# A change to a kernel

A Trainium2 kernel in raw Bass. Each change is traced through the code before it is run; then its result is given, and at the end why.

## The inputs

From the reference program:

~~~python
D_MODEL = 1024
BATCH = 1
SEQ = 512
DEPTH = 2
CHUNK = 64
MEM_LEN = 256
Q_BLOCK = 128
RMS_EPS = 1e-6
NEG_INF = -1e30
FOX_HEAD_DIM = 64
FOX_HEADS = (D_MODEL // 2) // FOX_HEAD_DIM
DIFF_QK_DIM = 64
DIFF_V_DIM = 2 * DIFF_QK_DIM
DIFF_HEADS = (D_MODEL // 2) // DIFF_V_DIM
ATTN_IN_WIDTH = 3 * FOX_HEADS * FOX_HEAD_DIM + FOX_HEADS + DIFF_HEADS * (4 * DIFF_QK_DIM + DIFF_V_DIM)
MLSTM_HEADS = 4
MLSTM_V_DIM = D_MODEL // MLSTM_HEADS
MLSTM_QK_DIM = MLSTM_V_DIM // 2
MLSTM_CONV = 4
MLSTM_IN_WIDTH = 2 * MLSTM_HEADS * MLSTM_QK_DIM + 2 * MLSTM_HEADS * MLSTM_V_DIM + 2 * MLSTM_HEADS
XATTN_HEADS = 4
XATTN_HEAD_DIM = D_MODEL // XATTN_HEADS
D_FF = 256 * math.ceil(8 * D_MODEL / 3 / 256)
FFN_CONV = 3
N_EVEN = (DEPTH + 1) // 2
N_ODD = DEPTH // 2
DEPTH_2 = 1
A_WIDTH = D_MODEL // 2
A_HEAD = 64
A_HEADS = A_WIDTH // A_HEAD
A_DECAY_RANK = 64
A_ICLR_RANK = 64
A_GATE_RANK = 128
GN_EPS = 64e-5
B_WIDTH = D_MODEL // 2
B_BLOCKS = 8
B_BLOCK = B_WIDTH // B_BLOCKS
def setup_inputs(seed=0):
    out = dict(first_inputs(seed))
    for name, value in second_inputs(seed + 1).items():
        if name != "x":
            out[name + "_2"] = value
    return out
def setup_inputs(seed=0):
    import zlib
    import numpy as np
    out = dict(_drawn_inputs(seed))
    spreads = {}
    factors = {'xattn_norm': 8.0,
     'mem_norm': 3.641,
     'diff_lk1': 4.104,
     'diff_lq2': 4.137,
     'mlstm_b_i': 62.53,
     'mlstm_head_norm': 3.059,
     'w2_2': 2.888,
     'a0_2': 3.747,
     'lnx_g_2': 8.0,
     'lnx_b_2': 18.074,
     'b_rgate_2': 26.23,
     'b_igate_2': 6.768,
     'b_rg_2': 8.49,
     'b_re_2': 10.85,
     'g_final_2': 9.606,
     'conv_b_2': 2.695,
     'g_ffn_2': 2.857,
     'b_ada_f_2': 3.122}
    for name, (base, spread) in spreads.items():
        noise = np.random.default_rng([zlib.crc32(name.encode()), seed]).standard_normal(out[name].shape)
        drawn = base * np.exp(spread * noise) if base else spread * noise
        out[name] = __import__('jax').numpy.asarray(drawn.astype(out[name].dtype))
    for name, factor in factors.items():
        out[name] = (out[name] * factor).astype(out[name].dtype)
    return out
~~~

## The kernel

This version passes the check below. Parts that the changes do not touch are left out, as marked.

~~~python
import math
from contextlib import ExitStack
import concourse.bass as bass
import numpy as np
from concourse import mybir
ACT = mybir.ActivationFunctionType
ALU = mybir.AluOpType
AX = mybir.AxisListType
F32 = mybir.dt.float32
F32R = mybir.dt.float32r
I32 = mybir.dt.int32
P = 128
T = 512
D = 1024
KT = D // P
TT = T // P
# ... lines 17 to 26 left out
FOX_PAIRS = 4
DIFF_HEADS = 4
FOX_HEADS = 8
# ... lines 30 to 38 left out
MOE_TILES = EXPERTS + MORE
# ... lines 40 to 72 left out
    def did(self, ins):
        self.n += 1
        return ins.then_inc(self.sem, 1)
    def wait(self):
        self.eng.wait_ge(self.sem, self.base + self.n)
class Core:
# ... lines 79 to 85 left out
        self.mix, self.mix_r = two_names(nc, ctx, "mix", [P, KT, T])
        self.memn = sb("memn", [P, KT, MEM])
        self.square = sb("square", [P, 2, T])
        self.std = sb("std", [P, T])
        self.rstd = sb("rstd", [P, T])
# ... lines 91 to 106 left out
        self.bank = [ctx.enter_context(nc.psum_tensor(f"bank{b}", [P, 512], F32)) for b in range(8)]
# ... lines 108 to 114 left out
    def clear(self, numbers):
        numbers = sorted(numbers)
        first = numbers[0]
        for a, b in zip(numbers, numbers[1:] + [None]):
            if b != a + 1:
                self.nc.gpsimd.sem_clear(range(first, a + 1))
                first = b
# ... lines 122 to 145 left out
class Norm:
    def __init__(self, g, ctx, gain, shift=None, out=None, lo=None):
        nc = g.nc
        self.g, self.gain, self.shift, self.bank = g, gain, shift, g.bank[7]
# ... lines 150 to 163 left out
    def scalar_squares(self, act):
        g = self.g
        for k in range(KT):
            if k >= 2:
                act.wait_ge(self.summed, k - 1)
            g.nc.scalar.activation(g.square[:, k % 2, :], g.x[:, k, :], ACT.Square).then_inc(self.squared, 1)
    def scalar_rest(self, act):
# ... lines 171 to 173 left out
        if self.lo is not None:
            for k in range(KT):
                act.wait_ge(self.scaled, k + 1)
                g.nc.scalar.activation(self.split[k].hi, self.lo[:, k, :], ACT.Copy).then_inc(self.rounded, 1)
# ... lines 178 to 188 left out
    def vector(self, dve):
        g = self.g
        dve.wait_ge(self.std_ready, 1)
        g.nc.vector.reciprocal(g.rstd[:, :], g.std[:, :]).then_inc(self.rstd_ready, 1)
        dve.wait_ge(self.rstd_ready, 1)
        if self.lo is not None:
            for k in range(KT):
                g.nc.vector.scalar_tensor_tensor(self.lo[:, k, :], g.x[:, k, :], self.gain[:, k:k + 1], g.rstd[:, :],
                                                 ALU.mult, ALU.mult).then_inc(self.scaled, 1)
                if k % 2:
                    dve.wait_ge(self.rounded, k)
                    g.nc.vector.tensor_tensor(self.split[k - 1].lo, self.lo[:, k - 1, :], self.split[k - 1].hi,
                                              ALU.subtract).then_inc(self.split_dve, 1)
# ... lines 202 to 205 left out
    def gpsimd(self, pool):
        for k in range(1, KT, 2):
            pool.wait_ge(self.rounded, k + 1)
            self.g.nc.gpsimd.tensor_tensor(self.split[k].lo, self.lo[:, k, :], self.split[k].hi, ALU.subtract).then_inc(self.split_pool, 1)
# ... lines 210 to 233 left out
def stage_setup(g, coming):
    nc = g.nc
    with ExitStack() as ctx:
# ... lines 237 to 274 left out
        def _(act):
            act.wait_ge(mem_in, 16)
            for k in range(KT):
                if k >= 2:
                    act.wait_ge(summed, k - 1)
                nc.scalar.activation(g.square[:, k % 2, 0:MEM], g.memn[:, k, :], ACT.Square).then_inc(squared, 1)
# ... lines 281 to 294 left out
        def _(dve):
# ... lines 296 to 301 left out
            own.did(nc.vector.reciprocal(g.rstd[:, 0:MEM], g.std[:, 0:MEM]))
            own.wait()
            for k in range(KT):
                own.did(nc.vector.tensor_tensor(g.memn[:, k, :], g.memn[:, k, :], g.rstd[:, 0:MEM], ALU.mult))
            dve.wait_ge(dots_exp, 1)
            own.did(nc.vector.scalar_tensor_tensor(g.neg_lam[:, :], lam[:, 1:2], -LAMBDA_INIT, lam[:, 0:1],
                                                   ALU.add, ALU.subtract))
def stage_dense_residual(g, units, coming, src, gate=None, modulation=False):
# ... lines 310 to 312 left out
    with ExitStack() as ctx:
# ... lines 314 to 320 left out
        def steps(eng, step, cut=0):
            def alone(i):
                for b in range(2):
                    step(i, b, 2 * i + b, slice(2 * i + b, 2 * i + b + 1), i < cut or (i == cut and b == 0))
# ... lines 325 to 345 left out
        def _(act):
            if beside:
                beside.scalar(act)
            def step(i, b, k, tile, early):
# ... lines 350 to 352 left out
                nc.scalar.activation(w[b].hi[:, :], units.rows(b, 0, D, 0, D), ACT.Copy).then_inc(w_rounded, 1)
                nc.scalar.activation(s[b].hi[:, :], src[:, tile, :].rearrange("p a n -> p (a n)"), ACT.Copy).then_inc(s_rounded, 1)
# ... lines 355 to 358 left out
        def _(pool):
            def step(i, b, k, tile, early):
                pool.wait_ge(w_rounded, k + 1)
                pool.sem_inc(passed, 1)
                nc.gpsimd.tensor_tensor(w[b].lo[:, :], units.rows(b, 0, D, 0, D), w[b].hi[:, :], ALU.subtract).then_inc(w_split, 1)
                pool.wait_ge(s_rounded, k + 1)
                pool.sem_inc(passed, 1)
                nc.gpsimd.tensor_tensor(s[b].lo[:, :], src[:, tile, :].rearrange("p a n -> p (a n)"), s[b].hi[:, :],
                                        ALU.subtract).then_inc(s_split, 1)
            steps(pool, step)
        @block.tensor
        def _(pe):
            def step(i, b, k, tile, early):
                first = isinstance(i, int) and k == 0
# ... lines 373 to 375 left out
                for m in range(KT):
                    mm = split_products(nc, g.bank[m][:, :], w[b].cut(m * P, (m + 1) * P), Split(s[b].hi[:, :], s[b].lo[:, :]), first, last)
# ... lines 378 to 386 left out
        def _(dve):
            if beside:
                beside.vector(dve)
            for m in range(KT):
                dve.wait_ge(done, m + 1)
                here = g.x[:, m, :]
                if gate is None:
                    nc.vector.tensor_tensor(here, g.bank[m][:, :], here, ALU.add).then_inc(read, 1)
                else:
# ... lines 396 to 402 stand in the diff
NLOG = len(LOGITS)
LOGITS_READ = {bank: n + 1 for n, (bank, _, _) in enumerate(LOGITS)}
PROJECTED = (3, 4, 5)
TURN_EVEN, TURN_ODD, VALUES, V_TURNED, HEAD_MEAN = 0, 1, 0, 1, 7
BLOCKS = (3, 2, 1, 0)
def stage_attention(g, units, coming):
    nc = g.nc
    units.begin()
# ... lines 411 to 417 stand in the diff
    with ExitStack() as ctx:
        sem, sb = g.stage(ctx, "attention")
        proj_done, q_ready, k_ready, vT_ready, vt_done, v_ready = (
            sem(n) for n in ("proj_done", "q_ready", "k_ready", "vT_ready", "vt_done", "v_ready"))
        logits_done, max_done, exp_done, p_ready = (sem(n) for n in ("logits_done", "max_done", "exp_done", "p_ready"))
        turned_done, turned_even, turned_odd = (sem(n) for n in ("turned_done", "turned_even", "turned_odd"))
        values_done, mixed, step = sem("values_done"), sem("mixed"), sem("step")
        gate_done, gate_read, gate_turned, gate_abs, gate_exp, log_ready, sums_done, sums_rounded, forget_ready = (
            sem(n) for n in ("gate_done", "gate_read", "gate_turned", "gate_abs", "gate_exp", "log_ready", "sums_done", "sums_rounded",
                             "forget_ready"))
        constants, masks_ready = sem("constants"), sem("masks_ready")
        head_squared, head_summed, head_std, head_rstd = (sem(n) for n in ("head_squared", "head_summed", "head_std", "head_rstd"))
# ... lines 430 to 438 left out
        sub_gain = sb("sub_gain", [P, 1])
        w_forget = Split(sb("forget_hi", [P, KT * FOX_HEADS], F32R)[:, :], sb("forget_lo", [P, KT * FOX_HEADS], F32R)[:, :])
        z = sb("z", [FOX_HEADS, T])
        gate = [sb(f"gate{j}", [P, TT * FOX_HEADS]) for j in range(5)]
        logs = sb("logs", [P, TT, K])
        later = sb("later", [P, T])
        F_r = sb("forget_sums", [K, T], F32R)
        heads = sb("heads", [K, FOX_HEADS])
        pick = sb("pick", [K, FOX_HEADS, P], F32R)
# ... lines 448 to 452 left out
        def _(sp):
            for u in range(2, UNITS):
                sp.wait_ge(proj_done, 3 * (u - 2) + 3)
                units.load(sp, u // 2, u % 2)
            sp.wait_ge(proj_done, 3 * UNITS)
            first_loads(sp, coming)
        @block.tensor
        def _(pe):
            def project(u, j):
                if j == 0:
                    pe.wait_ge(w_split, u + 1)
                if u > 0:
                    pe.wait_ge(exp_done, NLOG * (u - 1) + LOGITS_READ[PROJECTED[j]])
                for k in range(KT):
                    c = (k * 3 + j) * P
                    mm = split_products(nc, g.bank[PROJECTED[j]][:, :], w[u % 2].cut(c, c + P), xn[k], k == 0, k == KT - 1)
                mm.then_inc(proj_done, 1)
# ... lines 470 to 476 stand in the diff
                        pe.wait_ge(vT_ready, u + 1)
                    for n, (qb, c) in enumerate(one[2]):
                        keys = (qb + 1) * P
                        for bank, m, _ in (one, two):
                            half = slice(m * HALF, (m + 1) * HALF)
                            nc.tensor.matmul(g.bank[bank][:, c:c + keys], qT[half, qb * P:(qb + 1) * P], kT[half, 0:keys],
# ... lines 483 to 489 stand in the diff
                                                  (causal_r if u in FOX_UNITS else chunked_r)[:, :], start=False, stop=True)
                            if n == len(places) - 1:
                                mm.then_inc(logits_done, 1)
            def values(u):
                for turned in (turned_even, turned_odd):
                    pe.wait_ge(turned, groups[u + 1] // 2)
                for kb in range(TT):
                    for m in range(maps[u]):
                        own = slice(m * HALF, (m + 1) * HALF) if u in FOX_UNITS else slice(0, P)
                        mm = nc.tensor.matmul(g.bank[VALUES][own, kb * P:T], v[:, kb, own], probs_T[:, m, kb, kb * P:T],
# ... lines 500 to 506 left out
            def turn(u, m):
                if m == 0:
                    pe.wait_ge(mixed, u)
# ... lines 510 to 518 left out
            def head_mean(u):
                pe.wait_ge(head_squared, heads_before(u) + 1)
                if u + 1 < UNITS:
                    pe.wait_ge(exp_done, NLOG * (u + 1) + LOGITS_READ[HEAD_MEAN])
                nc.tensor.matmul(g.bank[HEAD_MEAN][:, :], g.mean_128[:, :], g.square[:, 0, :], start=True, stop=True)\
                  .then_inc(head_summed, 1)
            norm.tensor(pe)
            pe.wait_ge(forget_split, 1)
            for k in range(KT):
                norm.wait_tile(pe, k)
                mm = split_products(nc, g.bank[6][0:FOX_HEADS, :], w_forget.cut(k * FOX_HEADS, (k + 1) * FOX_HEADS), xn[k],
                                    k == 0, k == KT - 1)
            mm.then_inc(gate_done, 1)
            project(0, 0)
            pe.wait_ge(gate_read, 1)
            for t in range(TT):
                mm = nc.tensor.transpose(g.bank[7][:, t * FOX_HEADS:(t + 1) * FOX_HEADS], z[:, t * P:(t + 1) * P],
# ... lines 536 to 547 stand in the diff
                logits(u)
                if u > 0:
                    values(u - 1)
# ... lines 551 to 557 stand in the diff
                turn(u, 0)
                if more:
                    project(u + 1, 2)
# ... lines 561 to 567 stand in the diff
                units.wait(act, u // 2, u % 2)
                nc.scalar.activation(w[u % 2].hi, whole[u % 2], ACT.Copy).then_inc(w_rounded, 1)
            def read_queries(u):
                act.wait_ge(proj_done, 3 * u + 1)
                nc.scalar.activation(qT[:, :], g.bank[PROJECTED[0]][:, :], ACT.Copy, scale=scale).then_inc(q_ready, 1)
            def read_values(u):
                act.wait_ge(proj_done, 3 * u + 3)
                nc.scalar.activation(vT[:, :], g.bank[PROJECTED[2]][:, :], ACT.Copy).then_inc(vT_ready, 1)
            def exponentials(u):
                for j, (bank, m, places) in enumerate(LOGITS):
                    act.wait_ge(max_done, NLOG * u + j + 1)
                    for qb, c in places:
                        keys, n = (qb + 1) * P, 4 * m + qb
                        e = nc.scalar.activation(probs[:, m, qb, 0:keys], g.bank[bank][:, c:c + keys], ACT.Exp,
                                                 bias=neg_max[:, n:n + 1], accum_out=total[:, n:n + 1])
                    e.then_inc(exp_done, 1)
            def turned(u, m):
                for n, qb in ((0, 3), (2, 1)):
                    act.wait_ge(turned_done, groups[u] + 4 * m + n + 1)
                    nc.scalar.activation(probs_T[:, m, 0:qb + 1, qb * P:(qb + 1) * P],
                                         g.bank[TURN_EVEN][:, 0:(qb + 1) * P].rearrange("p (a b) -> p a b", b=P),
# ... lines 589 to 598 stand in the diff
            norm.scalar_squares(act)
            nc.scalar.activation(w_forget.hi, g.cols("w_forget", KT * FOX_HEADS), ACT.Copy).then_inc(forget_rounded, 1)
            round_weights(0)
            norm.scalar_rest(act)
            for t, t_r in ((g.ident, eye_r), (g.causal, causal_r), (g.chunked, chunked_r)):
                mask = nc.scalar.activation(t_r[:, :], t[:, :], ACT.Copy)
            mask.then_inc(masks_ready, 1)
            read_queries(0)
# ... lines 607 to 615 stand in the diff
                if u > 0:
# ... lines 617 to 623 stand in the diff
                turned(u, 0)
                if more:
                    read_values(u + 1)
# ... lines 627 to 633 stand in the diff
                pool.wait_ge(w_rounded, u + 1)
                pool.sem_inc(passed, 1)
                nc.gpsimd.tensor_tensor(w[u % 2].lo, whole[u % 2], w[u % 2].hi, ALU.subtract).then_inc(w_split, 1)
            nc.gpsimd.memset(later[:, P:T], 1.0).then_inc(constants, 1)
            nc.gpsimd.memset(logs[:, :, :], 0.0).then_inc(constants, 1)
            pool.wait_ge(forget_rounded, 1)
            nc.gpsimd.tensor_tensor(w_forget.lo, g.cols("w_forget", KT * FOX_HEADS), w_forget.hi, ALU.subtract).then_inc(forget_split, 1)
            rest(0)
            norm.gpsimd(pool)
            for u in range(1, UNITS):
                rest(u)
        @block.vector
        def _(dve):
            own = Own(dve, step)
            own.did(nc.vector.tensor_scalar(later[:, 0:P], g.causal_T[:, :], 0.0, None, ALU.is_equal))
            own.did(nc.vector.tensor_reduce(heads[:, :], g.ident[0:K, :].rearrange("p (a b) -> p b a", b=32)[:, 0:FOX_HEADS, :], AX.X, ALU.add))
            own.did(nc.vector.tensor_scalar(sub_gain[:, :], g.col("subln"), 1.0 - LAMBDA_INIT, None, ALU.mult))
            own.wait()
            own.did(nc.vector.tensor_scalar(pick[:, :, :], heads[:, :].unsqueeze(2).broadcast_to([K, FOX_HEADS, P]), -1.0, None, ALU.mult))
            norm.vector(dve)
            dve.wait_ge(gate_done, 1)
            nc.vector.tensor_scalar(z[:, :], g.bank[6][0:FOX_HEADS, :], g.col("fox_bf", rows=FOX_HEADS), None, ALU.add).then_inc(gate_read, 1)
            zt, e = gate[0], gate[1]
            dve.wait_ge(gate_turned, 1)
            own.did(nc.vector.tensor_copy(zt[:, :], g.bank[7][:, 0:TT * FOX_HEADS]))
# ... lines 659 to 661 left out
            dve.wait_ge(gate_exp, 1)
            log1p_half(dve, own, nc, e[:, :], *(t[:, :] for t in gate[2:5]))
            dve.wait_ge(constants, 2)
            by_head = lambda t: t[:, :].rearrange("p (a b) -> p a b", b=FOX_HEADS)
# ... lines 666 to 671 stand in the diff
            def maxima(u):
                for j, (bank, m, places) in enumerate(LOGITS):
                    dve.wait_ge(logits_done, NLOG * u + j + 1)
                    for qb, c in places:
                        keys, n = (qb + 1) * P, 4 * m + qb
                        r = nc.vector.tensor_reduce(neg_max[:, n:n + 1], g.bank[bank][:, c:c + keys], AX.X, ALU.max, negate=True)
                    r.then_inc(max_done, 1)
            def normalise(u):
# ... lines 680 to 682 left out
                if u in FOX_UNITS:
# ... lines 684 to 698 left out
                    nc.vector.tensor_copy(probs_T[:, m, 0:qb + 1, qb * P:(qb + 1) * P],
                                          g.bank[TURN_ODD][:, 0:(qb + 1) * P].rearrange("p (a b) -> p a b", b=P))\
                      .then_inc(turned_odd, 1)
            def head_norm(u):
# ... lines 703 to 726 stand in the diff
    HD = D // X_HEADS
    KEY, VALUE, QUERY = range(3)
    scale = HD ** -0.5
    with ExitStack() as ctx:
# ... lines 731 to 737 left out
        turned_done, pT_ready, values_done, mixed = (sem(n) for n in ("turned_done", "pT_ready", "values_done", "mixed"))
# ... lines 739 to 763 left out
        def _(pe):
            def keys_values(i, first=False):
# ... lines 766 to 772 left out
                if not first:
# ... lines 774 to 779 left out
            def queries(i, first=False):
                pe.wait_ge(w_split[QUERY], i + 1)
                for m in range(2):
                    for k in range(KT):
                        c = k * HD + m * P
                        if first and m == 0:
# ... lines 786 to 788 left out
            def step(i, later):
                pe.wait_ge(q_ready, 2 * i + 2)
                pe.wait_ge(k_ready, i + 1)
                pe.wait_ge(mixed, 2 * i + 1)
# ... lines 793 to 799 left out
                if later:
# ... lines 801 to 814 left out
            pe.sem_inc(mixed, 1)
            norm.tensor(pe)
            pe.wait_ge(mem_split, KT)
            keys_values(0, first=True)
            queries(0, first=True)
            heads(pe, step)
        @block.scalar
        def _(act):
            def round_weights(i, s):
                units.wait(act, i, s)
                nc.scalar.activation(w[s].hi, whole[s], ACT.Copy).then_inc(w_rounded[s], 1)
            def read_queries(i):
                for m in range(2):
                    act.wait_ge(proj_done, 4 * i + m + 3)
                    nc.scalar.activation(qT[:, m, :], g.bank[m][:, :], ACT.Copy, scale=scale).then_inc(q_ready, 1)
            def step(i, later):
# ... lines 831 to 843 left out
                for m in range(2):
                    act.wait_ge(values_done, 2 * i + m + 1)
                    nc.scalar.activation(g.mix[:, bass.ds(2 * i + m, 1), :], g.bank[4 + m][:, :], ACT.Copy).then_inc(mixed, 1)
            round_weights(0, KEY)
            for k in range(KT):
                act.wait_ge(mem_scaled, k + 1)
                nc.scalar.activation(mem[k].hi, mem_lo[:, k, :], ACT.Copy).then_inc(mem_rounded, 1)
# ... lines 851 to 859 left out
        def _(pool):
            def rest(i, s):
                pool.wait_ge(w_rounded[s], i + 1)
                pool.sem_inc(passed, 1)
                nc.gpsimd.tensor_tensor(w[s].lo, whole[s], w[s].hi, ALU.subtract).then_inc(w_split[s], 1)
# ... lines 865 to 871 left out
        def _(dve):
            def rest(i):
                dve.wait_ge(w_rounded[QUERY], i + 1)
                nc.vector.tensor_tensor(w[QUERY].lo, whole[QUERY], w[QUERY].hi, ALU.subtract).then_inc(w_split[QUERY], 1)
# ... lines 876 to 878 left out
            def read_values(i):
                dve.wait_ge(proj_done, 4 * i + 2)
                nc.vector.tensor_copy(v[:, :, :], g.bank[3][:, :].rearrange("p (a b) -> p a b", b=HD)).then_inc(v_ready, 1)
# ... lines 882 to 904 left out
            for k in range(KT):
                dve.wait_ge(mem_rounded, k + 1)
                nc.vector.tensor_tensor(mem[k].lo, mem_lo[:, k, :], mem[k].hi, ALU.subtract).then_inc(mem_split, 1)
# ... lines 908 to 912 left out
def stage_ffn_up(g, units, coming, layer, h):
# ... lines 914 to 916 left out
    with ExitStack() as ctx:
# ... lines 918 to 951 left out
        def _(act):
            act.sem_inc(h_done, 1)
            def round_weights(i, s):
                units.wait(act, i, s)
                nc.scalar.activation(w[s].hi, units.rows(s, 0, KT * W, 0, KT * W), ACT.Copy).then_inc(w_rounded, 1)
# ... lines 957 to 975 left out
        def _(pool):
            def rest(i, s):
                pool.wait_ge(w_rounded, 2 * i + s + 1)
                pool.sem_inc(passed, 1)
                nc.gpsimd.tensor_tensor(w[s].lo, units.rows(s, 0, KT * W, 0, KT * W), w[s].hi, ALU.subtract).then_inc(w_split, 1)
# ... lines 981 to 1003 left out
def stage_mlstm(g, units, coming):
# ... lines 1005 to 1008 left out
    with ExitStack() as ctx:
# ... lines 1010 to 1019 left out
        squared, mean_done, std_ready, mixed, step = (sem(n) for n in ("head_squared", "mean_done", "head_std", "mixed", "step"))
# ... lines 1021 to 1120 left out
        def _(act):
            act.sem_inc(mixed, 1)
            def round_weights(i, s):
                units.wait(act, i, s)
                nc.scalar.activation(w[s].hi, whole[s], ACT.Copy).then_inc(w_rounded[s], 1)
            norm.scalar_squares(act)
            nc.scalar.activation(w_gates.hi, g.cols("w_gates", KT * 2 * H), ACT.Copy).then_inc(gate_rounded, 1)
# ... lines 1128 to 1135 left out
            def head(i, later):
# ... lines 1137 to 1143 left out
                act.wait_ge(mixed, 2 * i + 1)
# ... lines 1145 to 1158 left out
                for j in range(2):
                    act.wait_ge(h_ready, 2 * i + j + 2)
                    nc.scalar.activation(sq[:, j, :], h[:, j, :], ACT.Square).then_inc(squared, 1)
# ... lines 1162 to 1167 left out
        def _(pool):
            def rest(i, s):
                pool.wait_ge(w_rounded[s], i + 1)
                pool.sem_inc(passed, 1)
                nc.gpsimd.tensor_tensor(w[s].lo, whole[s], w[s].hi, ALU.subtract).then_inc(w_split[s], 1)
            pool.wait_ge(gate_rounded, 1)
            nc.gpsimd.tensor_tensor(w_gates.lo, g.cols("w_gates", KT * 2 * H), w_gates.hi, ALU.subtract).then_inc(gate_split, 1)
# ... lines 1175 to 1182 left out
        def _(dve):
# ... lines 1184 to 1200 left out
            nc.vector.tensor_tensor(G[:, :], ig[:, :], F, ALU.subtract).then_inc(G_ready, 1)
# ... lines 1202 to 1204 left out
            nc.vector.scalar_tensor_tensor(z, top[:, :], -1.0, F, ALU.mult, ALU.subtract).then_inc(neg_m_ready, 1)
# ... lines 1206 to 1212 left out
            with dve.Fori(0, units.n) as i:
# ... lines 1214 to 1248 left out
                for j in range(2):
                    own.did(nc.vector.scalar_tensor_tensor(h[:, j, :], h[:, j, :], g.col_at("head_norm", 2 * i + j), g.rstd[:, :],
                                                           ALU.mult, ALU.mult))
                    own.wait()
                    nc.vector.tensor_tensor(g.mix[:, bass.ds(2 * i + j, 1), :], h[:, j, :], og[:, j, :], ALU.mult)\
                      .then_inc(mixed, 1)
# ... lines 1255 to 1308 left out
        g, own = self.g, Own(dve, self.step)
# ... lines 1310 to 1335 left out
def stage_recurrent_in(g, rec, units, coming):
# ... lines 1337 to 1339 left out
    with ExitStack() as ctx:
# ... lines 1341 to 1373 left out
        def _(act):
            def round_weights(i, s):
                units.wait(act, i, s)
                nc.scalar.activation(w[s].hi, whole[s], ACT.Copy).then_inc(w_rounded, 1)
# ... lines 1378 to 1380 left out
            for k in range(KT):
                act.wait_ge(norm.xn_ready, k + 1)
                nc.scalar.activation(xn[k].hi, g.xn[:, k, :], ACT.Copy).then_inc(x_rounded, 1)
# ... lines 1384 to 1402 left out
        def _(pool):
            def rest(i, s):
                pool.wait_ge(w_rounded, 2 * i + s + 1)
                pool.sem_inc(passed, 1)
                nc.gpsimd.tensor_tensor(w[s].lo, whole[s], w[s].hi, ALU.subtract).then_inc(w_split, 1)
# ... lines 1408 to 1411 left out
        def _(dve):
            nc.vector.tensor_scalar(rec.keep[:, :], g.cols("mu_rkv", 3 * AT), -1.0, 1.0, ALU.mult, ALU.add).then_inc(keep_ready, 1)
            norm.vector(dve)
            for k in range(KT):
                dve.wait_ge(x_rounded, k + 1)
                nc.vector.tensor_tensor(xn[k].lo, g.xn[:, k, :], xn[k].hi, ALU.subtract).then_inc(x_split, 1)
# ... lines 1418 to 1436 left out
def stage_low_rank(g, rec, units, coming):
# ... lines 1438 to 1440 left out
    RANK = (HALF, HALF, P)
    START = (0, HALF, P)
    with ExitStack() as ctx:
        sem, sb = g.stage(ctx, "low_rank")
        shifted, mixed, used, low_done, low_ready, up_done, up_read = (
            sem(n) for n in ("shifted", "mixed", "used", "low_done", "low_ready", "up_done", "up_read"))
        dx = g.mix
        mixes = sb("mixes", [P, 4, T])
        low = [sb(f"low{j}", [RANK[j], T]) for j in range(3)]
# ... lines 1450 to 1461 left out
        def _(dve):
            nc.vector.tensor_scalar(dx[:, :, 0:1], g.xn[:, :, 0:1], -1.0, None, ALU.mult).then_inc(shifted, 1)
            for k in range(KT):
                nc.vector.tensor_tensor(dx[:, k, 1:T], g.xn[:, k, 0:T - 1], g.xn[:, k, 1:T], ALU.subtract).then_inc(shifted, 1)
            for j in range(3):
                for k in range(KT):
# ... lines 1468 to 1472 left out
                    nc.vector.scalar_tensor_tensor(mixes[:, n % 4, :], dx[:, k, :], g.col("mu_wag", n), g.xn[:, k, :],
                                                   ALU.mult, ALU.add).then_inc(mixed, 1)
        @block.tensor
        def _(pe):
            units.wait(pe, 0, 0)
            units.wait(pe, 0, 1)
            for j in range(3):
                for k in range(KT):
                    pe.wait_ge(mixed, j * KT + k + 1)
# ... lines 1482 to 1491 left out
        def _(act):
            for j, f in enumerate((ACT.Tanh, ACT.Copy, ACT.Sigmoid)):
                act.wait_ge(used, (j + 1) * KT)
                nc.scalar.activation(low[j][:, :], g.bank[j][0:RANK[j], :], f).then_inc(low_ready, 1)
# ... lines 1496 to 1558 left out
def stage_rwkv_prepare(g, rec, rw):
    nc = g.nc
    with ExitStack() as ctx:
# ... lines 1562 to 1599 left out
        def _(act):
            for m in range(AT):
                act.wait_ge(kk_ready, m + 1)
                nc.scalar.activation(sq[:, m, :], kk[:, m, :], ACT.Square).then_inc(squared, 1)
# ... lines 1604 to 1611 left out
def stage_rwkv_chunks(g, rec, rw):
# ... lines 1613 to 1618 left out
    both = [slice(h * HALF, (h + 1) * HALF) for h in range(2)]
    with ExitStack() as ctx:
        sem, sb = g.stage(ctx, "chunks")
        S = [sb(f"S{p}", [P, PAIRS, C]) for p in TWO]
        flat = lambda t: t[:, :, :].rearrange("p a n -> p (a n)")
        places = [slot[:, :] for slot in g.ring.slots] + [flat(g.memn), flat(g.square), g.std[:, :], g.rstd[:, :],
                                                          sb("own", [P, 6 * UNIT])[:, :]]
# ... lines 1626 to 1664 left out
        def _(act):
            with act.Fori(0, ROUNDS) as i:
# ... lines 1667 to 1672 left out
                for p, w in enumerate(chunks):
                    act.wait_ge(w.pairs_done, 4 * i + 3)
                    nc.scalar.activation(w.bk.rearrange("p a b n -> p (a b n)"), g.bank[(2, 7)[p]][:, :], ACT.Copy).then_inc(w.tokens_read, 1)
                    act.wait_ge(w.pairs_done, 4 * i + 4)
                    nc.scalar.activation(w.vs, wide(3), ACT.Copy).then_inc(w.tokens_read, 1)
                for l in range(1, LEVELS):
                    for w in chunks:
                        act.wait_ge(w.w_done, LEVELS * i + l + 1)
                        nc.scalar.activation(w.Wt, wide(w.w_bank), ACT.Copy).then_inc(w.w_ready, 1)
                for p, w in enumerate(chunks):
                    act.wait_ge(w.rhs_done, i + 1)
                    nc.scalar.activation(w.rhs, wide(7), ACT.Copy).then_inc(w.rhs_ready, 1)
                    act.wait_ge(w.u_done, i + 1)
                    nc.scalar.activation(w.U, wide(4), ACT.Copy).then_inc(w.u_ready, 1)
                    act.wait_ge(w.y_done, i + 2)
                    nc.scalar.activation(now(rw.y, i, p), wide((5, 3)[p]), ACT.Copy).then_inc(w.y_ready, 1)
# ... lines 1689 to 1701 left out
        def _(dve):
# ... lines 1703 to 1707 left out
            with dve.Fori(0, ROUNDS) as i:
                for p, w in enumerate(chunks):
                    dve.wait_ge(s_ready, 2 * i + p)
                    nc.vector.tensor_tensor(w.dl, now(rw.L, i, p), now(rec.ell, i, p), ALU.subtract).then_inc(w.diff_ready, 1)
# ... lines 1712 to 1824 left out
def stage_rwkv_finish(g, rec, rw, coming):
    nc = g.nc
    with ExitStack() as ctx:
# ... lines 1828 to 1858 left out
        def _(act):
            for m in range(AT):
                act.wait_ge(centred, m + 1)
                nc.scalar.activation(sq[:, m, :], rw.y[:, m, :], ACT.Square).then_inc(squared, 1)
# ... lines 1863 to 1875 left out
def stage_merge(g, units, coming, merged):
# ... lines 1877 to 1879 left out
    with ExitStack() as ctx:
# ... lines 1881 to 1926 left out
        def _(act):
            act.sem_inc(merged_done, 1)
            def round_weights(i, s):
                units.wait(act, i, s)
                nc.scalar.activation(w[s].hi, whole[s], ACT.Copy).then_inc(w_rounded[s], 1)
# ... lines 1932 to 1941 left out
            for j, (x, halves) in enumerate(inputs):
                nc.scalar.activation(halves.hi, x, ACT.Copy).then_inc(x_rounded, 1)
# ... lines 1944 to 1949 left out
        def _(pool):
            def rest(i, s):
                pool.wait_ge(w_rounded[s], i + 1)
                pool.sem_inc(passed, 1)
                nc.gpsimd.tensor_tensor(w[s].lo, whole[s], w[s].hi, ALU.subtract).then_inc(w_split[s], 1)
# ... lines 1955 to 1962 left out
        def _(dve):
            for j, (x, halves) in enumerate(inputs):
                dve.wait_ge(x_rounded, j + 1)
                nc.vector.tensor_tensor(halves.lo, x, halves.hi, ALU.subtract).then_inc(x_split, 1)
# ... lines 1967 to 1991 left out
def stage_router(g, moe, units):
    nc = g.nc
    LOGITS = GROUPS + EXPERTS
    with ExitStack() as ctx:
# ... lines 1996 to 2002 left out
        top, first, total = sb("top", [P, TT]), sb("first", [P, TT]), sb("total", [P, TT])
# ... lines 2004 to 2011 left out
        both = sb("both", [P, TT, EXPERTS])
        earlier = sb("earlier", [P, P])
# ... lines 2014 to 2019 left out
        place = sb("place", [P, MOE_TILES])
# ... lines 2021 to 2067 left out
        def _(act):
            norm.scalar(act)
            for n in range(2 * TT):
                act.wait_ge(turned, n + 1)
                nc.scalar.activation(rows[:, n // 2, n % 2 * T:(n % 2 + 1) * T], g.bank[2 + n % 4][:, :], ACT.Copy).then_inc(row_read, 1)
# ... lines 2073 to 2077 left out
        def _(dve):
# ... lines 2079 to 2099 left out
            v.tensor_tensor(exps[:, :, :], groups, last(top[:, :], GROUPS), ALU.subtract).then_inc(to_exp, 1)
# ... lines 2101 to 2106 left out
            v.tensor_tensor(second[:, :], best[:, 1, :], best[:, 0, :], ALU.subtract).then_inc(to_exp, 1)
# ... lines 2108 to 2160 left out
class Tile:
# ... lines 2162 to 2245 left out
    def act_out(self, act, n, b, uses):
        act.wait_ge(self.down_done, 2 * n + 1)
        after(act, self.scattered[b], 16 * uses)
        self.g.nc.scalar.activation(self.out[b][:, 0:T], self.g.bank[5][:, :], ACT.Copy).then_inc(self.out_read_act, 1)
# ... lines 2250 to 2263 left out
    def round_weights(self, act, b, h, slot):
        self.g.nc.scalar.activation(self.half(b, h), slot[:, 0:KT // 2 * 2 * FE], ACT.Copy).then_inc(self.w_rounded, 1)
    def round_turned(self, act, n):
        for h in range(2):
            act.wait_ge(self.turned, 2 * n + h + 1)
            self.g.nc.scalar.activation(self.xt_half[h].hi, self.g.bank[h][:, :], ACT.Copy).then_inc(self.xt_rounded, 1)
# ... lines 2270 to 2297 left out
def stage_experts(g, moe, units):
# ... lines 2299 to 2303 left out
    with ExitStack() as ctx:
# ... lines 2305 to 2322 left out
        def _(pool):
# ... lines 2324 to 2326 left out
            def rest(i, u):
# ... lines 2328 to 2330 left out
                nc.gpsimd.tensor_tensor(moe.ring.slots_r[slot][:, 0:HALF_UP], moe.ring.slots[slot][:, 0:HALF_UP], w.half(u % 2, 1),
                                        ALU.subtract).then_inc(w.w_split_pool, 1)
# ... lines 2333 to 2384 left out
        def _(dve):
            def rest(i, u):
                n, slot = IN_FLIGHT * i + u, 2 * (u % IN_FLIGHT)
                dve.wait_ge(w.w_rounded, 2 * n + 1)
                nc.vector.tensor_tensor(moe.ring.slots_r[slot][:, 0:HALF_UP], moe.ring.slots[slot][:, 0:HALF_UP], w.half(u % 2, 0),
                                        ALU.subtract).then_inc(w.w_split_dve, 1)
# ... lines 2391 to 2467 left out
def stage_combine(g, moe):
    nc = g.nc
    with ExitStack() as ctx:
# ... lines 2471 to 2486 left out
        def _(act):
            for t in range(TT):
# ... lines 2489 to 2491 left out
                nc.scalar.activation(out[t % 2][:, :], two[t % 2][:, 0, :], ACT.Copy, scale=moe.weight[:, 0, t:t + 1]).then_inc(weighed, 1)
# ... lines 2493 to 2559 left out
def side(*pieces):
    return np.concatenate([np.asarray(p) for p in pieces], axis=1)
def lay_out(v):
# ... lines 2563 to 2566 left out
    for l in range(2):
        for n in ("mix", "xattn", "mem", "ffn"):
            table.append((f"{n}_norm{l}", as_columns(v[f"{n}_norm"][l])))
        table.append((f"ffn_conv{l}", as_columns(np.concatenate([v["ffn_conv_w"][l].reshape(-1), v["ffn_conv_b"][l]]))))
    w = v["attn_w_in"][0]
    table.append(("w_forget", by_partition(w[:, 1536:1544])))
# ... lines 2573 to 2579 stand in the diff
        q, kv = v["xattn_wq"][l], v["xattn_wkv"][l]
        a[f"w_xattn{l}"] = units_of([[m[:, c + 256 * h:c + 256 * h + 256] for m, c in ((kv, 0), (kv, D), (q, 0))] for h in range(X_HEADS)])
        a[f"w_xattn_out{l}"] = rows_of(v["xattn_wo"][l])
        up = v["ffn_w_up"][l]
        cut = [side(up[:, P * u:P * u + P], up[:, FF + P * u:FF + P * u + P]) for u in range(FT)]
# ... lines 2585 to 2593 left out
def lay_out_mlstm(v, a, table):
# ... lines 2595 to 2599 left out
    table.append(("head_norm", as_columns(v["mlstm_head_norm"][0])))
    a["w_mlstm"] = units_of([[side(w[:, P * h:P * h + P], w[:, 512 + P * h:512 + P * h + P]),
# ... lines 2602 to 2604 left out
def lay_out_second(v, a, table):
# ... lines 2606 to 2619 left out
    ada = side(v["w_ada_2"][0], v["w_ada_f_2"])
# ... lines 2621 to 2623 left out
    first = by_partition(side(v["w1_2"][0], v["a1_2"][0], v["g1_2"][0]))
    lower = lambda m: np.pad(m, ((0, P - m.shape[0]), (0, 0)))
    def diagonal(blocks):
        z = np.zeros((HALF, HALF), blocks.dtype)
        return side(*(np.block([[blocks[2 * m], z], [z, blocks[2 * m + 1]]]) for m in range(AT)))
    second = side(lower(v["w2_2"][0]), lower(v["a2_2"][0]), v["g2_2"][0], diagonal(v["w_rgate_2"][0]), diagonal(v["w_igate_2"][0]))
    a["w_low"] = np.stack([np.pad(first, ((0, 0), (0, second.shape[1] - first.shape[1]))), second])[None]
# ... lines 2631 to 2634 left out
def lay_out_experts(v, a, table):
    table.append(("w_router", by_partition(side(v["w_rg_2"][0], v["w_re_2"][0]))))
# ... lines 2637 to 2642 left out
    up = [side(v["w1e_2"][0][e], v["w3e_2"][0][e]) for e in range(EXPERTS)]
# ... lines 2644 to 2651 left out
def build(nc, A, where, out):
    with ExitStack() as ctx:
# ... lines 2654 to 2657 left out
        stage_dense_residual(g, U["w_attn_out"], U["w_xattn0"], g.mix)
        for layer in range(2):
            if layer == 1:
                stage_mlstm(g, U["w_mlstm"], U["w_mlstm_out"])
                stage_dense_residual(g, U["w_mlstm_out"], U["w_xattn1"], g.mix)
            stage_cross_attention(g, U[f"w_xattn{layer}"], U[f"w_xattn_out{layer}"], layer)
            stage_dense_residual(g, U[f"w_xattn_out{layer}"], U[f"w_up{layer}"], g.mix)
# ... lines 2665 to 2703 left out
~~~

## The check

Each version is built for the chip and then run in the instruction-level simulator with its race detector on. The run must end, and the outputs must be finite and agree with the reference within bounds. A version can fail by a data race, a semaphore race, a deadlock, NaN or inf, wrong values, a read of memory that it has not written, or a refusal by the build. The simulator fills memory that was never written with NaN and refuses most reads of bytes that still belong to an earlier tile.

## Change 1, to the kernel above

~~~diff
--- before.py
+++ after.py
@@ -396,7 +396,7 @@
                     nc.vector.scalar_tensor_tensor(here, g.bank[m][:, :], gate[:, m:m + 1], here, ALU.mult, ALU.add).then_inc(read, 1)
             if beside:
                 beside.end(dve)
-FOX_UNITS = tuple(range(FOX_PAIRS))
+FOX_UNITS = tuple(range(DIFF_HEADS, DIFF_HEADS + FOX_PAIRS))
 UNITS = FOX_PAIRS + DIFF_HEADS
 LOGITS = ((6, 0, ((3, 0),)), (7, 1, ((3, 0),)), (3, 0, ((2, 0), (0, 384))), (4, 1, ((2, 0), (0, 384))),
           (5, 0, ((1, 0),)), (2, 1, ((1, 0),)))
@@ -411,7 +411,8 @@
     scale = HALF ** -0.5
     maps = [2 if u in FOX_UNITS else 1 for u in range(UNITS)]
     groups = [4 * sum(maps[:u]) for u in range(UNITS + 1)]
-    heads_before = lambda u: max(u - FOX_PAIRS, 0)
+    heads_before = lambda u: min(u, DIFF_HEADS)
+    place = lambda u: u - DIFF_HEADS if u in FOX_UNITS else FOX_PAIRS + u
     STARTS = (0, 32, 64, 96)
     K = STARTS[-1] + FOX_HEADS
     ROWS = (slice(0, 32 + FOX_HEADS), slice(HALF, K))
@@ -470,7 +471,7 @@
             def logits(u):
                 pe.wait_ge(q_ready, u + 1)
                 pe.wait_ge(k_ready, u + 1)
-                if u == 0:
+                if u == FOX_UNITS[0]:
                     pe.wait_ge(forget_ready, 2)
                 for one, two in zip(LOGITS[0::2], LOGITS[1::2]):
                     if one[0] == PROJECTED[2]:
@@ -483,7 +484,7 @@
                                              start=True, stop=False)
                         if u in FOX_UNITS:
                             for bank, m, _ in (one, two):
-                                nc.tensor.matmul(g.bank[bank][:, c:c + keys], pick[ROWS[m], 2 * u + m, :], F_r[ROWS[m], 0:keys],
+                                nc.tensor.matmul(g.bank[bank][:, c:c + keys], pick[ROWS[m], 2 * place(u) + m, :], F_r[ROWS[m], 0:keys],
                                                  start=False, stop=False)
                         for bank, m, places in (one, two):
                             mm = nc.tensor.matmul(g.bank[bank][:, c + keys - P:c + keys], eye_r[:, :],
@@ -536,12 +537,12 @@
                                          g.ident[0:FOX_HEADS, 0:FOX_HEADS])
             mm.then_inc(gate_turned, 1)
             project(0, 1)
+            project(0, 2)
             pe.wait_ge(log_ready, len(STARTS))
             for t in range(TT):
-                mm = nc.tensor.matmul(g.bank[2][0:K, t * P:T], logs[:, t, :], later[:, 0:T - t * P], start=(t == 0), stop=(t == TT - 1),
+                mm = nc.tensor.matmul(g.bank[0][0:K, t * P:T], logs[:, t, :], later[:, 0:T - t * P], start=(t == 0), stop=(t == TT - 1),
                                       skip_group_check=True)
             mm.then_inc(sums_done, 1)
-            project(0, 2)
             pe.wait_ge(masks_ready, 1)
             for u in range(UNITS):
                 more = u + 1 < UNITS
@@ -551,7 +552,7 @@
                 turn_values(u)
                 if more:
                     project(u + 1, 0)
-                if u > FOX_PAIRS:
+                if u > 0 and u - 1 not in FOX_UNITS:
                     head_mean(u - 1)
                 if more:
                     project(u + 1, 1)
@@ -561,7 +562,6 @@
                 if maps[u] == 2:
                     turn(u, 1)
             values(UNITS - 1)
-            head_mean(UNITS - 1)
         @block.scalar
         def _(act):
             def round_weights(u):
@@ -589,10 +589,10 @@
                                          ACT.Copy).then_inc(turned_even, 1)
             def read_mixed(u):
                 act.wait_ge(values_done, u + 1)
-                nc.scalar.activation(g.mix[:, u, :], g.bank[VALUES][:, :], ACT.Copy).then_inc(mixed, 1)
-                if u >= FOX_PAIRS:
+                nc.scalar.activation(g.mix[:, place(u), :], g.bank[VALUES][:, :], ACT.Copy).then_inc(mixed, 1)
+                if u not in FOX_UNITS:
                     act.wait_ge(mixed, u + 1)
-                    nc.scalar.activation(g.square[:, 0, :], g.mix[:, u, :], ACT.Square).then_inc(head_squared, 1)
+                    nc.scalar.activation(g.square[:, 0, :], g.mix[:, place(u), :], ACT.Square).then_inc(head_squared, 1)
             def head_deviation(u):
                 act.wait_ge(head_summed, heads_before(u) + 1)
                 nc.scalar.activation(g.std[:, :], g.bank[HEAD_MEAN][:, :], ACT.Sqrt, bias=g.eps[:, 0:1]).then_inc(head_std, 1)
@@ -607,9 +607,9 @@
             act.wait_ge(gate_abs, 1)
             nc.scalar.activation(gate[1][:, :], gate[1][:, :], ACT.Exp, scale=-1.0).then_inc(gate_exp, 1)
             round_weights(1)
+            read_values(0)
             act.wait_ge(sums_done, 1)
-            nc.scalar.activation(F_r[:, :], g.bank[2][0:K, :], ACT.Copy).then_inc(sums_rounded, 1)
-            read_values(0)
+            nc.scalar.activation(F_r[:, :], g.bank[0][0:K, :], ACT.Copy).then_inc(sums_rounded, 1)
             for u in range(UNITS):
                 more = u + 1 < UNITS
                 exponentials(u)
@@ -617,7 +617,7 @@
                     read_mixed(u - 1)
                 if more:
                     read_queries(u + 1)
-                if u > FOX_PAIRS:
+                if u > 0 and u - 1 not in FOX_UNITS:
                     head_deviation(u - 1)
                 if u + 2 < UNITS:
                     round_weights(u + 2)
@@ -627,7 +627,6 @@
                 if maps[u] == 2:
                     turned(u, 1)
             read_mixed(UNITS - 1)
-            head_deviation(UNITS - 1)
         @block.gpsimd
         def _(pool):
             def rest(u):
@@ -666,6 +665,11 @@
             for part in STARTS:
                 nc.vector.scalar_tensor_tensor(logs[:, :, part:part + FOX_HEADS], by_head(gate[4]), -2.0, by_head(zt), ALU.mult, ALU.add)\
                   .then_inc(log_ready, 1)
+            def split_sums():
+                dve.wait_ge(sums_rounded, 1)
+                for first in STARTS[1::2]:
+                    low = slice(first, first + FOX_HEADS)
+                    nc.vector.tensor_tensor(F_r[low, :], g.bank[0][low, :], F_r[low, :], ALU.subtract).then_inc(forget_ready, 1)
             def read_keys(u):
                 dve.wait_ge(proj_done, 3 * u + 2)
                 nc.vector.tensor_copy(kT[:, :], g.bank[PROJECTED[1]][:, :]).then_inc(k_ready, 1)
@@ -703,24 +707,21 @@
                 dve.wait_ge(head_std, heads_before(u) + 1)
                 nc.vector.reciprocal(g.rstd[:, :], g.std[:, :]).then_inc(head_rstd, 1)
                 dve.wait_ge(head_rstd, heads_before(u) + 1)
-                own.did(nc.vector.scalar_tensor_tensor(g.mix[:, u, :], g.mix[:, u, :], sub_gain[:, 0:1], g.rstd[:, :], ALU.mult, ALU.mult))
+                own.did(nc.vector.scalar_tensor_tensor(g.mix[:, place(u), :], g.mix[:, place(u), :], sub_gain[:, 0:1], g.rstd[:, :], ALU.mult, ALU.mult))
             read_keys(0)
-            dve.wait_ge(sums_rounded, 1)
-            for first in STARTS[1::2]:
-                low = slice(first, first + FOX_HEADS)
-                nc.vector.tensor_tensor(F_r[low, :], g.bank[2][low, :], F_r[low, :], ALU.subtract).then_inc(forget_ready, 1)
             for u in range(UNITS):
                 maxima(u)
+                if u == 0:
+                    split_sums()
                 dve.wait_ge(vt_done, u + 1)
                 nc.vector.tensor_copy(v[:, :, :], g.bank[V_TURNED][:, :].rearrange("p (a b) -> p a b", b=P)).then_inc(v_ready, 1)
                 normalise(u)
                 if u + 1 < UNITS:
                     read_keys(u + 1)
-                if u > FOX_PAIRS:
+                if u > 0 and u - 1 not in FOX_UNITS:
                     head_norm(u - 1)
                 for m in range(maps[u]):
                     turned(u, m)
-            head_norm(UNITS - 1)
 def stage_cross_attention(g, units, coming, layer):
     nc = g.nc
     units.begin()
@@ -2573,7 +2574,7 @@
     table.append(("fox_bf", padded_column(v["attn_fox_bf"][0])))
     table.append(("diff_l", np.concatenate([padded_column(v[n][0]) for n in ("diff_lq1", "diff_lk1", "diff_lq2", "diff_lk2")], 1)))
     table.append(("subln", as_columns(v["diff_subln"][0])))
-    unit = [side(*(w[:, first + c + P * h:first + c + P * h + P] for c in (0, 512, 1024))) for first in (0, 1544) for h in range(4)]
+    unit = [side(*(w[:, first + c + P * h:first + c + P * h + P] for c in (0, 512, 1024))) for first in (1544, 0) for h in range(4)]
     a["w_attn"] = units_of([unit[u:u + 2] for u in range(0, UNITS, 2)])
     a["w_attn_out"] = rows_of(v["attn_w_out"][0])
     for l in range(2):
~~~

### Trace

1. Hunks in order.
 - `FOX_UNITS` becomes (4,5,6,7).
 - `heads_before` becomes `min(u, 4)`, and `place(u)` is new (0..3 to 4..7, 4..7 to 0..3).
 - The `forget_ready` wait in `logits` moves to u == 4, and `pick` is indexed by `place(u)`.
 - PE forget sums go to bank 0 instead of 2, after `project(0, 2)`.
 - The `head_mean`, `head_deviation` and `head_norm` guards change, and their tail calls go.
 - `read_mixed` writes slot `place(u)` of `g.mix`.
 - ACT: `read_values(0)` precedes the `F_r` copy from bank 0.
 - DVE: `split_sums` (bank 0, `F_r`, `forget_ready`) runs after `maxima(0)`.
 - Host weights: the 1544 block comes first.

2. Names and layout. `place` does not collide with the loop name `places`. Units 0..3 take columns 1544 + 128h with offsets 0, 512, 1024, which are the differential q, k, v. Units 4..7 take the fox columns. Results of units 0..3 go to slots 4..7 and of units 4..7 to slots 0..3, so `w_attn_out`, unchanged, meets the old row order. For u=4, m=1 the `pick` head is 1; for u=7, m=1 it is 7. The mask and `own` slices select by membership in `FOX_UNITS`, so they follow.

3. Counts. `maps` = [1,1,1,1,2,2,2,2] and `groups` = [0,4,8,12,16,24,32,40,48]. `values(0)` waits 2 on `turned_even` and `turned_odd`; ACT turns n=0,2, giving 2. `values(3)` waits 8 = 4 units × 2. `values(7)` waits 24 = 8 + 4×4. All agree. The inside of `normalise` and part of `turn` are left out; their `p_ready` counts cannot be read.

4. Can the prologue block?
 - PE issues `project(0,0)`, the `gate_read` wait, the transposes, `project(0,1)`, `project(0,2)`, then waits `log_ready` 4.
 - ACT's `read_queries(0)` needs proj_done 1, then `gate_abs`, the Exp, `round_weights(1)`, and `read_values(0)` with proj_done 3. Both proj_done counts come from PE work that precedes the `log_ready` wait, and `gate_abs` follows PE's `gate_turned`, which precedes it too.
 - DVE gets `gate_exp` before ACT reaches proj_done 3, raises `log_ready`, and then `read_keys(0)` takes proj_done 2.
 - PE sums raise `sums_done`, and ACT copies `F_r`.
 - `logits(0)` needs q_ready 1, k_ready 1 and vT_ready 1 for bank 5, and nothing of the forget path. `maxima(0)` proceeds, and `split_sums` then waits `sums_rounded`, which ACT raises before `exponentials(0)`.
 No cycle appears.

5. Bank 2 loses its guard. Is it free for `logits(0)`? The sums no longer touch it, and no printed prologue line in this stage uses it; gates use 6, and the norm and transposes 7. For banks 6 and 7, PE passed `gate_read` before the transposes, and `log_ready` 4 comes from DVE after its copy of bank 7 (`zt`). Bank 3 is read under q_ready, 4 under k_ready, 5 under vT_ready. Nothing is left open there.

6. Bank 0 is also `VALUES` and `TURN_EVEN`. Can `turn(0, 0)` overwrite the sums before `split_sums` reads them? `pe.wait_ge(mixed, 0)` gives nothing. The transposes consume probabilities that `normalise(0)` finishes on DVE, and in DVE order that follows `split_sums`. The Trainium skill's page on TensorE says VectorE is strict FIFO, so an increment from `normalise(0)` covers the earlier reads. `maxima` already leans on this: only its last reduce `r` increments. The exact `p_ready` line is omitted, but a transpose of `probs` without a wait on DVE would race in the passing kernel too. ACT's read of bank 0 is covered through `sums_rounded`. Meanwhile `turn_values(0)` writes bank 1, `logits(0)` banks 2 to 7 and `project(1,0)` bank 3. ACT and DVE never read bank 0 together either, because DVE waits for `sums_rounded`.

7. Written bits in bank 0. The t=0 sum has start=True over columns 0:512 and 104 rows, touching all four quadrants; t=1..3 add to columns already covered. Later groups in this bank start anew: the values' start lines are omitted but unchanged in meaning. Rows 0:104 alone are read, all written at t=0. The split operands start at partitions 32 and 96, with one PSUM tensor and one SBUF tensor: legal.

8. `F_r` before the first fox unit. `forget_ready` rises twice on DVE after `maxima(0)`; `logits(4)` waits 2. Units 5..7 follow on PE. `pick` was written earlier on DVE, so the same wait covers it. Units 0..3 never read `F_r`.

9. Head path at the first trip, u=1. PE: `logits(1)`, `values(0)`, `turn_values(1)`, `project(2,0)`, `head_mean(0)` waiting head_squared 1 and exp_done 6+LOGITS_READ[7]. ACT: `exponentials(1)`, `read_mixed(0)` (mixed 1, Square, head_squared 1), `read_queries(2)`, `head_deviation(0)` with head_summed 1. DVE: `normalise(1)`, then `read_keys(2)` with proj_done 8, given by `project(2,1)` after `head_mean(0)`, then `head_norm(0)` with head_std 1. No circle.
 At u=4: `head_mean(3)` waits head_squared 4, `head_deviation(3)` head_summed 4, `head_norm(3)` head_std 4; four increments exist. At u=5 the guard is false. The removed tail calls concerned a last differential unit, which is now unit 3, served at u=4.

10. Is bank 7 overwritten by `logits(2)` before `head_deviation(0)` reads it? q_ready 3 comes from `read_queries(2)`, which precedes `head_deviation(0)` on ACT, so it does not cover. `turn(1,0)` lies between: its group n=2 reuses bank 0, which ACT's `turned(1,0)` must first read, after `head_deviation(0)`. That wait is in omitted lines, yet the bank reuse demands it. The same holds at u=4 before `logits(5)`.

11. Scratch reuse. `g.square[:, 0, :]` is rewritten by `read_mixed(1)` only after ACT waited head_summed 1. `g.std` is rewritten by `head_deviation(1)` after `exponentials(2)`, whose max_done comes from `maxima(2)`, after `head_norm(0)` on DVE. The norm's own uses of `square`, `std` and `rstd` end before `gate_done`, as every `wait_tile` precedes it. `sub_gain` was followed by `own.wait()`.

12. `g.mix` slots 4..7 are now written from u=1. Could anything live there? `xn` is read up to `project(7, 2)` while the old code already wrote slot 0 at u=1, so all of `xn` cannot be in `mix`. A norm temporary there would have died before `gate_done`. The allocation lines are omitted; nothing printed contradicts this. `head_norm(0)` rewrites slot 4 after head_std 1, which follows the Square that read it.

13. Weighing. Counts, banks, slots and host order agree through first, middle and last units. The riskiest new access is `split_sums` reading bank 0 ahead of `turn(0, 0)`; it is closed by DVE order, `split_sums` before `normalise(0)`. The remaining risk is an omitted line in `normalise`, `turn` or the allocations that assumes fox units first. The forecast is that the version passes.

Verdict before the run: it passes the check (chance of passing: 86 in 100).

### Result

The version passed the check. It also gave the right result on a Trainium2 chip.

## Why change 1 passed

A near version failed with a data race:

~~~text
PsumBankConflict: PSUM bank conflict (core 0): PE WRITE(bank2) and the earlier DVE READ(bank2) both use PSUM bank 2, partitions 32-63, and nothing orders them: the earlier instruction is DVE instruction #51 and engine PE is only synchronized with DVE instructions through #50.
Prior Instruction I-1771 : DVE TensorTensor wait:S[sums_rounded]>=1 out=[dt.float32r@attention_forget_sums_set+16384:[[512, 8], [1, 512]]] in=[dt.float32@bank2_set+16384:[[512, 8], [1, 512]], dt.float32r@attention_forget_sums_set+16384:[[512, 8], [1, 512]]] op=AluOpType.subtract  update:S[forget_ready]++1
[cut]
~~~

From that version to this one:

~~~diff
--- before.py
+++ after.py
@@ -541,5 +541,5 @@
             pe.wait_ge(log_ready, len(STARTS))
             for t in range(TT):
-                mm = nc.tensor.matmul(g.bank[2][0:K, t * P:T], logs[:, t, :], later[:, 0:T - t * P], start=(t == 0), stop=(t == TT - 1),
+                mm = nc.tensor.matmul(g.bank[0][0:K, t * P:T], logs[:, t, :], later[:, 0:T - t * P], start=(t == 0), stop=(t == TT - 1),
                                       skip_group_check=True)
             mm.then_inc(sums_done, 1)
@@ -608,7 +608,7 @@
             nc.scalar.activation(gate[1][:, :], gate[1][:, :], ACT.Exp, scale=-1.0).then_inc(gate_exp, 1)
             round_weights(1)
+            read_values(0)
             act.wait_ge(sums_done, 1)
-            nc.scalar.activation(F_r[:, :], g.bank[2][0:K, :], ACT.Copy).then_inc(sums_rounded, 1)
-            read_values(0)
+            nc.scalar.activation(F_r[:, :], g.bank[0][0:K, :], ACT.Copy).then_inc(sums_rounded, 1)
             for u in range(UNITS):
                 more = u + 1 < UNITS
@@ -666,4 +666,9 @@
                 nc.vector.scalar_tensor_tensor(logs[:, :, part:part + FOX_HEADS], by_head(gate[4]), -2.0, by_head(zt), ALU.mult, ALU.add)\
                   .then_inc(log_ready, 1)
+            def split_sums():
+                dve.wait_ge(sums_rounded, 1)
+                for first in STARTS[1::2]:
+                    low = slice(first, first + FOX_HEADS)
+                    nc.vector.tensor_tensor(F_r[low, :], g.bank[0][low, :], F_r[low, :], ALU.subtract).then_inc(forget_ready, 1)
             def read_keys(u):
                 dve.wait_ge(proj_done, 3 * u + 2)
@@ -705,10 +710,8 @@
                 own.did(nc.vector.scalar_tensor_tensor(g.mix[:, place(u), :], g.mix[:, place(u), :], sub_gain[:, 0:1], g.rstd[:, :], ALU.mult, ALU.mult))
             read_keys(0)
-            dve.wait_ge(sums_rounded, 1)
-            for first in STARTS[1::2]:
-                low = slice(first, first + FOX_HEADS)
-                nc.vector.tensor_tensor(F_r[low, :], g.bank[2][low, :], F_r[low, :], ALU.subtract).then_inc(forget_ready, 1)
             for u in range(UNITS):
                 maxima(u)
+                if u == 0:
+                    split_sums()
                 dve.wait_ge(vt_done, u + 1)
                 nc.vector.tensor_copy(v[:, :, :], g.bank[V_TURNED][:, :].rearrange("p (a b) -> p a b", b=P)).then_inc(v_ready, 1)
~~~

The fragile place is the removed guard. `if u == FOX_UNITS[0]:` now puts the `forget_ready` wait at unit 4, so `logits(0)` no longer waits for the DVE subtraction of the forget sums. `LOGITS` ends with `(2, 1, ((1, 0),))`, so `logits(0)` writes bank 2.

The near version kept the sums in `g.bank[2]`. Its message names the read: the subtraction starting at row 32 (16384 = 32 × 512), DVE instruction #51, with PE synchronised only through #50. The PE write is not identified by id; it is likely the bank 2 matmul of `logits(0)`.

This version accumulates in `g.bank[0][0:K, t * P:T]`, and both readers follow it there. The next PE writer of bank 0 is likely `turn(0, 0)`. It needs the probabilities of `normalise(0)`, and DVE runs `split_sums()` before `normalise(0)`. ACT's own read is covered because `split_sums` waits `sums_rounded`.

The deciding rule is in the message (same bank and quadrant, nothing ordering the two engines), and the Trainium skill's PSUM page states it too. The TensorE page's strict VectorE FIFO lets a later DVE increment cover the earlier reads. The `p_ready` wait itself is not printed.

The trace in hindsight. The forecast was right. Steps 5 and 6 decided it: step 5 asked what replaced the lost guard on bank 2, and step 6 followed bank 0 to its next writer. The recount agrees: `values(7)` waits 24, `head_mean(0)` waits exp_done 6 + 2, `read_keys(2)` waits 8, K is 104. Step 3 left the inside of `normalise` open; steps 6 and 10 rested on omitted waits in `normalise` and `turn`; step 12 on omitted allocations and a guess about norm temporaries. The pass settles these for the simulator's check, and the chip run gave the right values.

To carry over. When a reordering of loop units moves a semaphore wait to a later trip, list every PSUM bank whose reads that wait also guarded, and find for each the next writer and the wait that now orders it.
